# A change to a kernel

A Trainium2 kernel in raw Bass. Each change is traced through the code before it is run; then its result is given, and at the end why.

## The inputs

From the reference program:

~~~python
D_MODEL = 1024
BATCH = 1
SEQ = 1024
DEPTH = 1
DEC_BATCH = 8
DEC_SEQ = 4
PAST_LEN = 2048
PAGE_SIZE = 128
HEAD_DIM = 64
A_HEADS = 8
A_WIDTH = A_HEADS * HEAD_DIM
B_HEADS = 8
B_KV_HEADS = 2
B_GROUP = B_HEADS // B_KV_HEADS
B_WIDTH = B_HEADS * HEAD_DIM
B_KV_WIDTH = B_KV_HEADS * HEAD_DIM
MIX_WIDTH = A_WIDTH + B_WIDTH
DECAY_LORA = 64
ICLR_LORA = 64
GATE_LORA = 128
SHIFT_W = 3 * A_WIDTH + DECAY_LORA + ICLR_LORA + GATE_LORA
IN_W = SHIFT_W + B_WIDTH + 2 * B_KV_WIDTH
WINDOW = 128
ATTN_BLOCK = 128
N_GROUPS = 4
EXPERTS_PER_GROUP = 4
N_EXPERTS = N_GROUPS * EXPERTS_PER_GROUP
TOP_K_INNER = 2
EXPERT_FF = 512
MOE_BLOCK = 128
RMS_EPS = 1e-6
LNX_EPS = 64e-5
DECAY_OFFSET = 0.5
kernel_name = "hymba_rwkv7_swa_sink_hiermoe_step"
~~~

The reference program's inputs, by name, type and shape:

~~~text
x_prompt: float32 [1, 1024, 1024]
x_sample: float32 [8, 4, 1024]
state_rwkv: float32 [1, 8, 8, 64, 64]
state_shift: float32 [1, 8, 1792]
cache_win_k: float32 [1, 8, 128, 2, 64]
cache_win_v: float32 [1, 8, 128, 2, 64]
norm_mix_g: float32 [1, 1024]
w_in: float32 [1, 1024, 2560]
mu_shift: float32 [1, 1792]
w_decay0: float32 [1, 512]
w_decay_up: float32 [1, 64, 512]
w_iclr0: float32 [1, 512]
w_iclr_up: float32 [1, 64, 512]
w_gate_up: float32 [1, 128, 512]
k_k: float32 [1, 512]
k_a: float32 [1, 512]
r_k: float32 [1, 8, 64]
lnx_g: float32 [1, 512]
lnx_b: float32 [1, 512]
attn_sink: float32 [1, 8]
attn_norm_g: float32 [1, 512]
w_out: float32 [1, 1024, 1024]
norm_ffn_g: float32 [1, 1024]
w_route_group: float32 [1, 1024, 4]
b_route_group: float32 [1, 4]
w_route_expert: float32 [1, 1024, 16]
b_route_expert: float32 [1, 16]
w_exp_gate: float32 [1, 16, 1024, 512]
w_exp_up: float32 [1, 16, 1024, 512]
w_exp_down: float32 [1, 16, 512, 1024]
norm_final_g: float32 [1024]
~~~

## The kernel

This version passes the check below. Parts that the changes do not touch are left out, as marked.

~~~python
import numpy as np
import concourse.bass as bass
from concourse import mybir
from contextlib import ExitStack
F32 = mybir.dt.float32
I32 = mybir.dt.int32
U8 = mybir.dt.uint8
ALU = mybir.AluOpType
ACT = mybir.ActivationFunctionType
AX = mybir.AxisListType
P = 128
D = 1024
KB = D // P
SEQ = 1024
DB, DT = 8, 4
NS = DB * DT
TOK = SEQ + NS
HD = 64
# ... lines 19 to 26 left out
NE = NG * EPG
FF = 512
HP = AH // 2
NT = SEQ // P
# ... lines 31 to 34 left out
NTT = NT + 1
CAP = 160
ROUNDS = -(-TOK // CAP)
LV = 6
CH = 64
NC = SEQ // CH
NB_ = 2
JB = NT // NB_
DECAY = float(np.exp(-0.5))
# ... lines 44 to 50 left out
SEMS = """consts vecs_in lora_in shift_in pad_zero x0 x1 x2 x3 sumsq ms_ok std_ok h_ok hT_ps hT_ok vec_ps vec_ok w0 w1 w2 p_ps p_ok
# ... lines 52 to 56 left out
sa_pe sa_act sa_dve r_dve r_act r_pe
sv_out sv_in st_in pool sr_ok sy_out sy_in st_out ys_ps ys_ok
ln_ok fs_pe fs_dve fs_act f_mean f_yc f_sq f_var f_std f_gate f_sc f_mx wo_in x2_in g_in g_ps g_x2 g_lg
h2o0 h2o1 hot hot_ps i_ok n_rounds
xa_ps xa_ok xb_ps xb_ok gu_ps sl_ok ac_ok ya_ps yo_act yo_dve yst0 yst1 round_done passed s_ok dve_r xg0 xg1
fin """
def constants():
    i = np.arange(P)
    ident = np.eye(P)
    head_ones = (i[:, None] // HD == i[None, :] // HD) * 1.0
    strict = (i[:, None] < i[None, :]) * 1.0
    r, k = i % CH, np.arange(CH)
    m64 = np.concatenate([r[:, None] < k[None, :], r[:, None] <= k[None, :]], axis=1) * 1.0
    eye64 = np.tile(np.eye(HD), (2, 1))
    ones = np.ones((P, P))
    iota = np.tile(np.arange(CAP), (P, 1))
    tile_ = np.arange(NT + 1)
    tokid = i[:, None] + P * tile_[None, :]
    table = np.concatenate([ident, head_ones, head_ones / HD, strict, m64, eye64, ones, iota, tokid, tokid < TOK, -(TOK + i[:, None]), -4 * (TOK + P + i[:, None] % 32), i[:, None] // 32], axis=1)
    levels = []
    for lv in range(LV):
        m = 1 << lv
        low = (k[:, None] // (2 * m) == k[None, :] // (2 * m)) & (k[:, None] % (2 * m) >= m) & (k[None, :] % (2 * m) < m)
        levels += [np.tile(low, (2, 1)), np.tile(low.T, (2, 1))]
    level = np.concatenate(levels, axis=1).astype(np.float32)
    slopes = 2.0 ** (-8.0 * np.arange(1, BH + 1) / BH)
    j = np.arange(2 * P)
    dist = i[:, None] + P - j[None, :]
    ok = (dist >= 0) & (dist < WIN)
    bias = np.stack([np.where(ok, -s * dist, -1e30) for s in slopes], axis=1)
    g, b, t = i // NS, i % NS // DT, i % DT
    j = np.arange(WIN)
    dist = t[:, None] + WIN - j[None, :]
    old = np.where(dist < WIN, dist, -1)
    jb, jt = np.arange(NS) // DT, np.arange(NS) % DT
# ... lines 92 to 98 stand in the diff
VECS = ["norm_mix_g", "mu_shift", "w_decay0", "w_iclr0", "k_k", "k_a", "r_k", "lnx_g", "lnx_b", "attn_norm_g"]
VEC_ROWS = [8, 14, 4, 4, 4, 4, 4, 4, 4, 4]
def program(nc, i, o):
    ctx = ExitStack()
    with ctx:
# ... lines 104 to 107 left out
        table = sb("table", [P, sum(TABLE_W.values())])
        at, T = 0, {}
        for n in TABLE:
            T[n] = table[:, at:at + TABLE_W[n]]
            at += TABLE_W[n]
        ident = T["ident"]
        level = sb("level", [P, 2 * LV * CH], U8)
# ... lines 115 to 128 left out
        def part(at, n):
            assert at + n <= ARENA, (at, n)
            return arena[:, at:at + n]
# ... lines 132 to 137 left out
        T0 = WR0 + 3 * D
        KN0 = T0 + 5 * W1
        SH0 = KN0 + 9 * W1
        wr = part(WR0, 3 * D).rearrange("p (s b c) -> p s b c", s=3, b=KB)
        xt = part(T0, 4 * D).rearrange("p (s d) -> p s d", s=4)
        sqj = part(T0 + 4 * D, D)
# ... lines 144 to 157 left out
        NU = BKV * NT
# ... lines 159 to 162 left out
        vtok = part(A0, 1024).rearrange("p (c d) -> p c d", c=NT)
# ... lines 164 to 208 left out
        NTT = NT + 1
        MX = pT[:, 0:8, 1:1 + TOK]
        X20 = 8 * W
        X2 = part(X20, NTT * D).rearrange("p (t d) -> p t d", t=NTT)
        wo8 = part(WR0 + 6144, 8 * D).rearrange("p (b n) -> p b n", b=8)
# ... lines 214 to 219 left out
        h2 = part(VM0, 2 * D).rearrange("p (s d) -> p s d", s=2)
        sqj2 = part(WR0 + D, D)
        sqj3 = part(F0 + 8192 + D, D)
        h2T = part(VM0 + 2 * D, 2 * D).rearrange("p (s b t) -> p s b t", s=2, b=KB)
        gffn = part(WR0, D)
        wr20 = part(F0 + 8192 + 2 * D, KB * 20).rearrange("p (b n) -> p b n", b=KB)
        rbias = part(F0 + 8192 + 2 * D + 160, 20)
        R0 = F0 + 8192 + 2 * D + 180
        rt_ = {}
        for n, k in (("lg", 180), ("ga", 36), ("gb", 36), ("ohg", 36), ("prod", 144), ("leg", 36), ("oh1", 36), ("oh2", 36), ("OH1", 144), ("OH2", 144),
                     ("OHs", 144), ("tot", 144), ("rank", 144), ("cnt", 16), ("rk", 18), ("m", 9), ("gw", 9), ("m1", 9), ("m2", 9),
# ... lines 231 to 237 stand in the diff
        assert R0 + 2 * D <= ARENA, R0
        idxA = sb("idxA", [P, NE], I32)
# ... lines 240 to 246 left out
        h2_dram = nc.dram_tensor("h2_dram", [TOK, D], F32).ap()
        x_dram = nc.dram_tensor("x_dram", [TOK + CAP, D], F32).ap()
        E0 = X20 + NTT * D
        ew = part(E0, 2 * 3 * 4096)
        egate = [ew[:, n * 12288:n * 12288 + 4096].rearrange("p (b f) -> p b f", b=KB) for n in range(2)]
        eup = [ew[:, n * 12288 + 4096:n * 12288 + 8192].rearrange("p (b f) -> p b f", b=KB) for n in range(2)]
        edown = [ew[:, n * 12288 + 8192:(n + 1) * 12288].rearrange("p (b d) -> p b d", b=FF // P) for n in range(2)]
# ... lines 254 to 259 stand in the diff
        egl = part(4 * D + 2 * KB * CAP + 8 * CAP, 2 * CAP).rearrange("p (s c) -> p s c", s=2)
        Y0 = E0 + 24576
        eyA = part(Y0, 2 * D).rearrange("p (s d) -> p s d", s=2)
        assert Y0 + 2 * D <= F0 + 8192 + 2 * D + 180
        TQ = P // XB
        TD = D // TQ
        eyB = part(R0, 2 * TD).rearrange("p (s d) -> p s d", s=2)
        R0 += 2 * TD
        OHX = part(R0, 2 * NTT * 3 * NE).rearrange("p (m a e) -> p m a e", m=2 * NTT, a=3)
        R0 += 2 * NTT * 3 * NE
        wA = part(R0, NE)
        wB = part(R0 + NE, NE)
        assert R0 + 2 * NE <= ARENA
        yo = part(E0, NTT * D).rearrange("p (t d) -> p t d", t=NTT)
        x_quarters = x_dram.rearrange("r (j c) -> (r j) c", j=TQ)
        ps = ctx.enter_context(nc.psum_tensor("ps", [P, 8, 512], F32))
# ... lines 276 to 285 left out
        XL = [(0, 1), (1, 3), (3, 6), (6, NT)]
        X_IN = [16 * len(range(k, NTT, 4)) for k in range(4)]
        def toks(i):
            return P if i < NT else NS
        def cols(ap, i):
            if i < NT:
# ... lines 292 to 311 left out
        def alone(eng):
            eng.nop().then_inc(s["passed"], 1)
        @block.sync
        def _(sp):
            sp.dma_start(table[:, :], i["c_table"]).then_inc(s["consts"], 16)
            def load_x(t):
                if t >= 4:
                    sp.wait_ge(s["hT_ps"], 2 * (t - 3))
                src = i["x_prompt"][0, t * P:(t + 1) * P, :] if t < NT else i["x_sample"].rearrange("b t d -> (b t) d")
# ... lines 321 to 355 left out
            sp.dma_start(shin[:, :], i["state_shift"][0]).then_inc(s["shift_in"], 16)
# ... lines 357 to 360 left out
            sp.dma_start(levelf, i["c_level"]).then_inc(s["level_in"], 16)
            for dst, src in ((kc, "cache_win_k"), (vc, "cache_win_v")):
                sp.dma_start(dst, i[src][0].rearrange("b k v d -> k b (v d)")).then_inc(s["cache_in"], 16)
            sp.dma_start(abias, i["c_bias"]).then_inc(s["bias_in"], 16)
            sp.dma_start(sbias, i["c_sbias"]).then_inc(s["bias_in"], 16)
            sink = i["attn_sink"][0]
            sp.dma_start(sinkb, i["attn_sink"].to_broadcast([P, BH])).then_inc(s["bias_in"], 16)
            for kv in range(BKV):
                sp.dma_start(sinks[:, kv:kv + 1], sink[kv * GRP:(kv + 1) * GRP][:, None, None].to_broadcast([GRP, NS, 1])).then_inc(s["bias_in"], 16)
# ... lines 370 to 373 left out
            sp.dma_start(o["cache_win_v_prompt"][0, 0].rearrange("t v d -> t (v d)"), vtok[:, NT - 1, :]).then_inc(s["win_out"], 16)
            for n, (dst, src) in enumerate((("cache_win_k_sample", "cache_win_k"), ("cache_win_v_sample", "cache_win_v"))):
# ... lines 376 to 433 left out
            sp.dma_start(gffn, i["norm_ffn_g"].to_broadcast([P, D])).then_inc(s["g_in"], 16)
            sp.dma_start(wr20[:, :, 0:NG], i["w_route_group"][0].rearrange("(b p) n -> p b n", p=P)).then_inc(s["g_in"], 16)
            sp.dma_start(wr20[:, :, NG:NG + NE], i["w_route_expert"][0].rearrange("(b p) n -> p b n", p=P)).then_inc(s["g_in"], 16)
            sp.dma_start(rbias[:, 0:NG], i["b_route_group"].to_broadcast([P, NG])).then_inc(s["g_in"], 16)
            sp.dma_start(rbias[:, NG:NG + NE], i["b_route_expert"].to_broadcast([P, NE])).then_inc(s["g_in"], 16)
# ... lines 439 to 443 left out
            sp.dma_start(X2[:, 3, :], x_tiles[:, 3]).then_inc(s["x2_in"], 16)
            sp.wait_ge(s["f_mx"], 2 + 2 * HP)
# ... lines 446 to 451 stand in the diff
                sp.dma_start(o["state_rwkv_prompt"][0, 0, 2 * hp:2 * hp + 2].rearrange("h v k -> v h k"), Sout[hp].rearrange("v (h k) -> v h k", h=2)).then_inc(s["ptail_out"], 16)
            sp.wait_ge(s["ptail_out"], 16 * 6)
# ... lines 454 to 467 left out
            def one_round(r, later):
                if later:
# ... lines 470 to 478 left out
            with sp.Fori(1, ROUNDS) as r:
                with sp.If(rounds > r):
                    sp.wait_ge(s["round_done"], r)
                    alone(sp)
                    one_round(r, True)
            sp.wait_ge(s["round_done"], rounds)
            alone(sp)
            x_rows = x_dram[0:SEQ].rearrange("(t p) d -> p t d", p=P)
            for n, (a, b) in enumerate(XL):
                sp.dma_start(X2[:, a:b, :], x_rows[:, a:b]).then_inc(s[f"x{n}"], 16)
            sp.dma_start(X2[0:NS, NT, :], x_dram[SEQ:TOK]).then_inc(s["x3"], 16)
            for t in range(NTT):
                sp.wait_ge(s["fin"], t + 1)
                dst = o["y_prompt"][0, t * P:(t + 1) * P, :] if t < NT else o["y_sample"].rearrange("b t d -> (b t) d")
# ... lines 493 to 506 left out
        def _(pe):
# ... lines 508 to 510 left out
            pe.transpose(ps[:, 7, 0:nv], vecs_rows[:, :], ident[0:nv, 0:nv]).then_inc(s["vec_ps"], 1)
            def x_turn(t):
                pe.wait_ge(s["h_ok"], t + 1)
                n = toks(t)
                for j in range(2):
                    if t >= 2:
                        pe.wait_ge(s["hT_ok"], 2 * (t - 2) + j + 1)
                    for k in range(4):
                        last = pe.transpose(ps[:, 2 + 2 * (t % 2) + j, k * n:(k + 1) * n], xt[0:n, t % 4, (4 * j + k) * P:(4 * j + k + 1) * P],
                                            ident[0:n, 0:n])
# ... lines 521 to 538 left out
            def shift_turn():
                pe.wait_ge(s["shift_in"], 16)
                for c in range(14):
                    last = pe.transpose(ps[:, 7, P + c * DB:P + (c + 1) * DB], shin[:, c * P:(c + 1) * P], ident[0:DB, 0:DB])
                last.then_inc(s["shT_ps"], 1)
            def lora(hp):
                c = slice(hp * P, (hp + 1) * P)
                if hp == 0:
# ... lines 547 to 550 left out
                    pe.wait_ge(s["ob_ok"], NT)
# ... lines 552 to 861 left out
            def sf_turn(h, bank):
# ... lines 863 to 865 left out
                pe.transpose(ps[0:HD, bank, 0:P], NBT[h][:, chunk(NC - 1)], ident).then_inc(s["sf_ps"], 1)
            def g_mean(h, p, bank):
# ... lines 868 to 872 left out
                pe.matmul(ps[:, bank, :], T["head_mean"], YT[h][:, piece(p)], start=True, stop=True).then_inc(s["f_mean"], 1)
            def g_var(h, p, bank):
# ... lines 875 to 877 left out
                pe.matmul(ps[:, bank, :], T["head_mean"], gsq[:, piece(p)], start=True, stop=True).then_inc(s["f_var"], 1)
# ... lines 879 to 890 left out
            def y_mean():
                pe.wait_ge(s["ys_ok"], 1)
                pe.matmul(ps[:, 6, 0:P], T["head_mean"], yS.rearrange("p h t -> p (h t)"), start=True, stop=True).then_inc(s["fs_pe"], 1)
# ... lines 894 to 980 left out
            def later(b):
# ... lines 982 to 987 left out
            later(4)
            g_var(3, 0, 7)
            g_var(3, 1, 2)
            later(5)
            g_gate(3, 0, 3)
            later(6)
# ... lines 994 to 1001 left out
            for t in range(NTT):
# ... lines 1003 to 1006 left out
                for j in range(2):
                    if t >= 1:
                        pe.wait_ge(s["hT_ok"], 2 * NTT + 2 * (t - 1) + j + 1)
                    for k in range(4):
                        last = pe.transpose(ps[:, 2 + 4 * j, k * n:(k + 1) * n], h2[0:n, t % 2, (4 * j + k) * P:(4 * j + k + 1) * P], ident[0:n, 0:n])
# ... lines 1012 to 1014 left out
                    pe.wait_ge(s["g_in"], 16 * 5)
                for k in range(KB):
# ... lines 1017 to 1023 stand in the diff
                for j in range(2):
                    if not first:
                        pe.wait_ge(s["xa_ok"], 2 * g + (j - 1))
                    for k in range(4):
                        last = pe.transpose(ps[:, j, k * P:(k + 1) * P], xgA[:, a, (4 * j + k) * P:(4 * j + k + 1) * P], ident)
                    last.then_inc(s["xa_ps"], 1)
                if not first:
                    pe.wait_ge(s["xb_ok"], g)
                    alone(pe)
                for k in range(KB):
                    last = pe.transpose(ps[:, 2, k * XB:(k + 1) * XB], xgB[:, a, k * P:(k + 1) * P], ident[0:XB, 0:XB])
                last.then_inc(s["xb_ps"], 1)
            def gate_up(g, a, first):
# ... lines 1037 to 1039 left out
                for f in range(4):
                    if not (first and f < 2):
                        pe.wait_ge(s["ac_ok"], 4 * g + (f - 1))
                    for n, w in enumerate((egate, eup)):
                        for k in range(KB):
                            last = pe.matmul(ps[:, 3 + f % 2, n * CAP:(n + 1) * CAP], w[a][:, k, f * P:(f + 1) * P], xgT[:, a, k, :],
                                             start=(k == 0), stop=(k == KB - 1))
                    last.then_inc(s["gu_ps"], 1)
            def down(g, a, first):
# ... lines 1049 to 1058 left out
                for k in range(4):
                    for j in range(TQ):
                        last = pe.matmul(ps[j * XB:(j + 1) * XB, 7, 0:TD], eact[:, a, k, P:CAP], edown[a][:, k, j * TD:(j + 1) * TD],
# ... lines 1062 to 1076 stand in the diff
                turn(g0 + 1, 1, False)
                down(g0, 0, True)
                gate_up(g0 + 1, 1, False)
# ... lines 1080 to 1091 left out
            with pe.Fori(1, ROUNDS) as r:
                with pe.If(rounds > r):
                    pe.wait_ge(s["round_done"], r)
                    alone(pe)
                    one_round(r, True)
        @block.scalar
        def _(act):
# ... lines 1099 to 1104 left out
            def evict(q):
# ... lines 1106 to 1112 left out
                act.copy(pT[:, pos, a:a + m], ps[:, q % 2, 0:m]).then_inc(s["p_ok"], 1)
                if n >= 6 and g == 2:
                    act.wait_ge(s["p_ok"], q + 1)
                    c = SRC_BLOCK[pos]
                    act.copy(pT[:, pos, 1 + SEQ:W:DT + 1], shT[:, c * DB:(c + 1) * DB]).then_inc(s["prev_ok"], 1)
# ... lines 1118 to 1120 left out
            def gates(hp):
# ... lines 1122 to 1126 left out
                for g, (dst, bias) in enumerate(((tA, "w_decay0"), (tB, "w_iclr0"))):
                    for n, (a, m) in enumerate(G3B):
                        last = act.activation(dst[:, a:a + m], ps[:, 2 + 3 * g + n, 0:m], ACT.Sigmoid, bias=V[bias][:, hp:hp + 1])
# ... lines 1130 to 1147 left out
            def smp_copy(hp):
                for n in range(2):
# ... lines 1150 to 1152 left out
                    act.copy(smp[:, 3 * n:3 * n + 3, :], ps[0:NP5, 2 + n, 0:3 * P].rearrange("p (a c) -> p a c", a=3)).then_inc(s["smp_ok"], 1)
                act.wait_ge(s["ptail_ps"], hp + 1)
                for n, f in enumerate((K_, R_, V_)):
                    c = SRC_BLOCK[f(hp)]
                    last = act.copy(shout[:, c * P:(c + 1) * P], ps[0:1 + DB, 4, n * P:(n + 1) * P])
                last.then_inc(s["ptail_ok"], 1)
            def v_turned():
                act.wait_ge(s["sa_pe"], 1)
                act.copy(vtok.rearrange("p c d -> p (c d)").rearrange("p (b c) -> p b c", b=2), ps[:, 2:4, :])
                act.copy(klast, ps[:, 4, 0:P])
                act.copy(kvnew, ps[0:NS, 4, P:3 * P]).then_inc(s["sa_act"], 1)
            def a_exp(u):
# ... lines 1165 to 1167 left out
                for g in range(GRP):
                    last = act.activation(sc[:, u % 2, g, a:], sc[:, u % 2, g, a:], ACT.Exp, bias=ast[:, 4 * (u % 2) + g:4 * (u % 2) + g + 1],
                                          accum_out=ast[:, 8 + 4 * (u % 2) + g:9 + 4 * (u % 2) + g])
                last.then_inc(s["e_ok"], 1)
            def a_turned(u):
# ... lines 1173 to 1177 left out
                act.copy(pt[:, kv, :, first:, :], ps[:, 4:6, :].rearrange("p b (h k q) -> p (b h) k q", h=2, k=2)[:, :, first:, :]).then_inc(s["pt_ok"], 1)
            def a_store(t):
                act.wait_ge(s["ob_ps"], t + 1)
                act.copy(pT[:, Q_:Q_ + GRP, 1 + t * P:1 + (t + 1) * P], ps[:, 6, :].rearrange("p (g q) -> p g q", g=GRP)).then_inc(s["ob_ok"], 1)
            def s_cached(n):
                act.wait_ge(s["sa_pe"], 2 + n)
                act.copy(kcT[:, 4 * n:4 * n + 4, :].rearrange("p b k -> p (b k)"), ps[:, 7, :]).then_inc(s["sa_act"], 1)
            def s_scored(kv):
                act.wait_ge(s["sa_pe"], 4 + kv)
                act.copy(sst0[:, kv * P:(kv + 1) * P], ps[:, 7, 0:P])
                act.copy(sst1[:, kv * P:(kv + 1) * P], ps[0:NS, 7, P:2 * P]).then_inc(s["sa_act"], 1)
# ... lines 1189 to 1193 left out
            def s_turned():
                act.wait_ge(s["sa_pe"], 7)
                act.copy(spk0, ps[:, 7, 0:2 * P])
                act.copy(spk1, ps[0:NS, 7, 2 * P:4 * P]).then_inc(s["sa_act"], 1)
            def s_store():
                act.wait_ge(s["sa_pe"], 8)
                act.copy(qs[:, :], ps[:, 7, 0:P]).then_inc(s["sa_act"], 1)
# ... lines 1201 to 1221 left out
            act.copy(vecs[:, :], ps[:, 7, 0:sum(VEC_ROWS)]).then_inc(s["vec_ok"], 1)
            for t in range(1, 5):
                norm(t)
            for h in range(120):
# ... lines 1226 to 1230 left out
                elif h == 15:
                    act.wait_ge(s["shT_ps"], 1)
                    act.copy(shT[:, :], ps[:, 7, P:P + 14 * DB]).then_inc(s["shT_ok"], 1)
# ... lines 1234 to 1256 left out
            def b_root(p):
                act.wait_ge(s["f_var"], 2 * p + 2)
                act.activation(ps[:, 3, :], ps[:, 3, :], ACT.Ln, scale=1.0 / (BH * HD), bias=eps[:, 0:1]).then_inc(s["ln_ok"], 1)
                act.wait_ge(s["ln_ok"], HP + p + 1)
                act.activation(ps[:, 3, :], ps[:, 3, :], ACT.Exp, scale=-0.5).then_inc(s["f_std"], 1)
            def sf_copy(h, bank):
                act.wait_ge(s["sf_ps"], h + 1)
                act.copy(Sout[h], ps[0:HD, bank, 0:P]).then_inc(s["sf_ok"], 1)
# ... lines 1265 to 1268 left out
            def g_log(h, p, bank):
                act.wait_ge(s["f_var"], 4 + 2 * h + p + 1)
                act.activation(ps[:, bank, :], ps[:, bank, :], ACT.Ln, bias=eps[:, 1:2]).then_inc(s["ln_ok"], 1)
# ... lines 1272 to 1274 left out
            def y_copy():
                act.wait_ge(s["ys_ps"], 1)
                act.copy(yS.rearrange("p h t -> p (h t)"), ps[:, 6, 0:P]).then_inc(s["ys_ok"], 1)
# ... lines 1278 to 1281 left out
            def y_log():
                act.wait_ge(s["fs_pe"], 2)
                act.activation(grsS[:, 0:P], ps[:, 6, 0:P], ACT.Ln, bias=eps[:, 1:2])
                act.activation(grsS[:, P:P + NS], ps[:, 6, P:P + NS], ACT.Ln, scale=1.0 / (BH * HD), bias=eps[:, 0:1]).then_inc(s["fs_act"], 1)
# ... lines 1286 to 1288 left out
            for hp in range(HP):
# ... lines 1290 to 1292 left out
                for b in range(NB_):
# ... lines 1294 to 1297 left out
                    act.copy(Vt[:, b].rearrange("p j c -> p (j c)"), ps[:, 4 * b, :]).then_inc(s["rt_act"], 1)
                    act.wait_ge(s["rt_ps"], 4 * m + 3)
                    act.copy(Kt[:, b].rearrange("p j c -> p (j c)"), ps[:, 4 * b + 2, :]).then_inc(s["rt_act"], 1)
                    if m == 0:
                        act.wait_ge(s["scaled"], 2 * HP)
                    act.copy(TL[:, b], T["eye64"][:, None, :].to_broadcast([P, 2 * JB, CH])).then_inc(s["r_eye"], 1)
                    act.copy(TT[:, b], T["eye64"][:, None, :].to_broadcast([P, 2 * JB, CH])).then_inc(s["r_eye"], 1)
                for b in range(NB_):
                    m = 2 * hp + b
                    act.wait_ge(s["rg_ps"], m + 1)
                    act.copy(ZG[:, b, :, :, HD:], ps[:, 4 * b + 2:4 * b + 4, 0:JB * CH].rearrange("p u (j c) -> p u j c", j=JB)).then_inc(s["rg_ok"], 1)
# ... lines 1309 to 1311 left out
                for lv in range(1, LV):
                    for b in range(NB_):
                        act.wait_ge(s["ru_ps"], nth(hp, b, lv, LV - 1))
                        act.copy(U[:, b].rearrange("p (u j) t -> p u (j t)", u=2), ps[:, 4 * b:4 * b + 2, 0:JB * CH]).then_inc(s["ru_ok"], 1)
# ... lines 1316 to 1322 left out
                    elif hp == 1:
# ... lines 1324 to 1327 left out
                        elif lv == 5:
                            act.wait_ge(s["ptail_ps"], HP + 1)
                            act.copy(shout2, ps[0:1 + DB, 3, 0:2 * P]).then_inc(s["ptail_ok"], 1)
# ... lines 1331 to 1335 left out
                for b in range(NB_):
                    m = 2 * hp + b
                    act.wait_ge(s["rm_ps"], m + 1)
                    for u in range(2):
                        act.copy(M[:, b, u].rearrange("p j c -> p (j c)"), ps[:, 4 * b + u, :]).then_inc(s["rm_ok"], 1)
                for b in range(NB_):
                    m = 2 * hp + b
                    act.wait_ge(s["ryl_ps"], m + 1)
                    act.copy(by_chunk(YT[hp], b), ps[:, 4 * b + 2:4 * b + 4, 0:JB * CH].rearrange("p e (j t) -> p e j t", j=JB)).then_inc(s["ryl_ok"], 1)
# ... lines 1345 to 1362 left out
            for t in range(NTT):
# ... lines 1364 to 1369 left out
                act.activation(stat[0:n, 10 + t:11 + t], stat[0:n, t:t + 1], ACT.Sqrt, scale=1.0 / D, bias=eps[0:n, 0:1]).then_inc(s["std_ok"], 1)
                for j in range(2):
                    act.wait_ge(s["hT_ps"], 2 * NTT + 2 * t + j + 1)
                    if t >= 2:
                        act.wait_ge(s["g_lg"], t - 1)
                    act.copy(h2T[:, t % 2, 4 * j:4 * j + 4, 0:n], ps[:, 2 + 4 * j, 0:4 * n].rearrange("p (k c) -> p k c", k=4)).then_inc(s["hT_ok"], 1)
            act.wait_ge(s["r_dve"], 1)
# ... lines 1377 to 1382 stand in the diff
                    act.copy(xgT[:, a, 4 * j:4 * j + 4, 0:P], ps[:, j, :].rearrange("p (k c) -> p k c", k=4)).then_inc(s["xa_ok"], 1)
            def silu(g, a, first):
                for f in range(4):
# ... lines 1386 to 1388 left out
                    act.activation(egl[:, f % 2, :], ps[:, 3 + f % 2, 0:CAP], ACT.Silu).then_inc(s["sl_ok"], 1)
            def rows_out(r, e):
                g = NE * r + e
                if e >= 2:
                    act.wait_ge(s[f"yst{e % 2}"], 16 * NE * r + 32 * (e // 2))
# ... lines 1394 to 1399 stand in the diff
                    if e:
                        rows_out(r, e - 1)
                    silu(g0 + e, e % 2, e == 0)
# ... lines 1403 to 1406 left out
            with act.Fori(1, ROUNDS) as r:
                with act.If(rounds > r):
                    act.wait_ge(s["round_done"], r)
                    alone(act)
                    one_round(r, True)
            act.activation(stat[:, 40:41], eps[:, 0:1], ACT.Sqrt)
            for t in range(NTT):
                n = toks(t)
                for k, (a, b) in enumerate(XL):
# ... lines 1416 to 1419 left out
                act.activation(stat[0:n, 10 + t:11 + t], stat[0:n, t:t + 1], ACT.Sqrt, scale=1.0 / D, bias=eps[0:n, 0:1]).then_inc(s["std_ok"], 1)
        @block.vector
        def _(dve):
            chain = [0]
            def link(ins):
                chain[0] += 1
                ins.then_inc(s["dve"], 1)
                dve.wait_ge(s["dve"], chain[0])
# ... lines 1428 to 1433 left out
            def x_scale(t):
                n = toks(t)
                dve.wait_ge(s["sumsq"], t + 1)
                dve.tensor_scalar(stat[0:n, 10 + t:11 + t], stat[0:n, t:t + 1], 1.0 / D, RMS_EPS, ALU.mult, ALU.add).then_inc(s["ms_ok"], 1)
# ... lines 1438 to 1440 left out
            def x_turned(t):
# ... lines 1442 to 1444 left out
                for j in range(2):
# ... lines 1446 to 1449 left out
                    if t < NT:
                        dve.tensor_tensor(dst, src, g[:, :, None].to_broadcast([P, 4, n]), ALU.mult).then_inc(s["hT_ok"], 1)
# ... lines 1452 to 1463 left out
            def prepare(hp):
# ... lines 1465 to 1473 left out
                for c in range(NT):
                    last = dve.tensor_tensor_scan(tE[:, c * P:(c + 1) * P], T["ones"], tA[:, c * P:(c + 1) * P], 0.0, ALU.mult, ALU.add)
# ... lines 1476 to 1478 left out
                link(dve.tensor_tensor(c3, c3, gam[:, 0, hp, :][:, :, None].to_broadcast([P, NC, CH]), ALU.subtract))
# ... lines 1480 to 1482 left out
                for g, (a, m) in enumerate(G3B):
# ... lines 1484 to 1530 left out
            def a_norm(u):
# ... lines 1532 to 1537 left out
                dve.tensor_tensor(pn[:, :, a:], sc[:, b, :, a:], ast[:, 56 + 4 * b:60 + 4 * b][:, :, None].to_broadcast([P, GRP, 2 * P - a]), ALU.mult).then_inc(s["p_norm"], 1)
# ... lines 1539 to 1545 left out
            def s_norm():
# ... lines 1547 to 1549 left out
                dve.tensor_tensor(ssc, ssc, ast[:, 44:46][:, :, None].to_broadcast([P, 2, 160]), ALU.mult).then_inc(s["sa_dve"], 1)
# ... lines 1551 to 1623 left out
            def r_outer(hp, b):
# ... lines 1625 to 1629 left out
                dve.tensor_tensor(by_chunk(z_of(hp), b), src[:, 1], T["eye64"][:, None, None, :].to_broadcast([P, 2, JB, HD]), ALU.add).then_inc(s["re_ok"], 1)
            def r_states(hp, b):
# ... lines 1632 to 1634 left out
                dve.tensor_tensor(by_chunk(NBT[hp], b), ps[:, 4 * b:4 * b + 2, 0:JB * CH].rearrange("p e (j t) -> p e j t", j=JB),
                                  g[:, :, :, None].to_broadcast([P, 2, JB, HD]), ALU.mult).then_inc(s["rs_ok"], 1)
# ... lines 1637 to 1754 left out
            X = rt_
            by = lambda n, k: X[n].rearrange("p (t k) -> p t k", k=k)
            wide = lambda ap, k: ap[:, :, None].to_broadcast([P, NTT, k])
            lg = by("lg", 20)
            first4 = T["iota"][:, 0:4][:, None, :].to_broadcast([P, NTT, 4])
            def first_max(src, top, out, tmp):
                link(dve.tensor_tensor(tmp, src, wide(top, 4), ALU.is_equal))
                link(dve.scalar_tensor_tensor(out, first4, -4.0, tmp, ALU.add, ALU.mult))
                link(dve.tensor_reduce(X["den"], out, AX.X, ALU.min))
                link(dve.tensor_tensor(out, out, wide(X["den"], 4), ALU.is_equal))
            link(dve.memset(lg[:, NT, :], 0.0))
            dve.wait_ge(s["g_lg"], NTT)
            link(dve.tensor_tensor(lg[:, 0:NT, :], ps[:, 3, 0:NT * 20].rearrange("p (t k) -> p t k", k=20), rbias[:, None, :].to_broadcast([P, NT, 20]), ALU.add))
            link(dve.tensor_tensor(lg[0:NS, NT, :], ps[0:NS, 3, NT * 20:NTT * 20], rbias[0:NS, :], ALU.add))
            link(dve.tensor_reduce(X["m"], lg[:, :, 0:NG], AX.X, ALU.max))
            dve.tensor_tensor(by("ga", 4), lg[:, :, 0:NG], wide(X["m"], 4), ALU.subtract).then_inc(s["r_dve"], 1)
            first_max(lg[:, :, 0:NG], X["m"], by("ohg", 4), by("oh2", 4))
            le = lg[:, :, NG:].rearrange("p t (g j) -> p t g j", g=NG)
            pr = X["prod"].rearrange("p (t g j) -> p t g j", t=NTT, g=NG)
            leg, oh1, oh2 = by("leg", 4), by("oh1", 4), by("oh2", 4)
            link(dve.tensor_tensor(pr, le, by("ohg", 4)[:, :, :, None].to_broadcast([P, NTT, NG, EPG]), ALU.mult))
# ... lines 1776 to 1781 stand in the diff
            first_max(leg, X["m2"], oh2, by("ga", 4))
            dve.tensor_tensor(X["m2"], X["m2"], X["m1"], ALU.subtract).then_inc(s["r_dve"], 1)
            link(dve.tensor_reduce(X["gw"], by("gb", 4), AX.X, ALU.add))
            for name, oh in (("OH1", oh1), ("OH2", oh2)):
# ... lines 1786 to 1792 stand in the diff
            link(dve.tensor_tensor(X["den"], X["den"], X["gw"], ALU.mult))
            link(dve.reciprocal(wts2[:, 0, :], X["den"]))
            link(dve.tensor_tensor(wts2[:, 1, :], wts2[:, 0, :], X["m2"], ALU.mult))
            for k, name in enumerate(("OH1", "OH2")):
                ks = slice(k * NTT, (k + 1) * NTT)
# ... lines 1798 to 1811 stand in the diff
                link(dve.tensor_reduce(X["rk"][:, ks], by("prod", NE), AX.X, ALU.add))
            def turned(g, a):
                dve.wait_ge(s["xb_ps"], g + 1)
                dve.tensor_copy(xgT[:, a, :, P:CAP], ps[:, 2, 0:KB * XB].rearrange("p (k c) -> p k c", k=KB)).then_inc(s["xb_ok"], 1)
            def product(g, a):
                for f in range(4):
                    dve.wait_ge(s["sl_ok"], 4 * g + (f + 1))
                    dve.tensor_tensor(eact[:, a, f, :], egl[:, f % 2, :], ps[:, 3 + f % 2, CAP:2 * CAP], ALU.mult).then_inc(s["ac_ok"], 1)
# ... lines 1820 to 1827 left out
            def one_round(r, later):
                steps = [0]
                def again(ins):
# ... lines 1831 to 1842 stand in the diff
                again(dve.tensor_scalar(X["t16"], ps[:, 7, NE:2 * NE], -1.0, T["spareA"], ALU.add, ALU.mult))
                again(dve.tensor_tensor(X["t16"], ps[:, 7, 0:NE], X["t16"], ALU.add))
                dve.tensor_copy(rowA[:, :], X["t16"])
                again(dve.tensor_scalar(X["u16"], ps[:, 6, NE:2 * NE], -1.0, T["spareB"], ALU.add, ALU.mult))
                again(dve.scalar_tensor_tensor(X["u16"], ps[:, 6, 0:NE], float(TQ), X["u16"], ALU.mult, ALU.add))
                again(dve.tensor_scalar(X["u16"], X["u16"], T["quarter"], None, ALU.add))
# ... lines 1849 to 1861 stand in the diff
                    turned(g0 + e, e % 2)
                    if e:
                        rows_out(r, e - 1)
# ... lines 1865 to 1870 left out
            with dve.Fori(1, ROUNDS) as r:
                with dve.If(rounds > r):
                    dve.wait_ge(s["round_done"], r)
                    alone(dve)
                    one_round(r, True)
            def final(t):
# ... lines 1877 to 1883 stand in the diff
                final(t)
        @block.gpsimd
        def _(pool):
# ... lines 1887 to 1889 left out
            pool.tensor_copy(level[:, :], levelf).then_inc(s["level_ok"], 1)
# ... lines 1891 to 1897 left out
            def link(ins):
                chain[0] += 1
                ins.then_inc(s["pool"], 1)
                pool.wait_ge(s["pool"], chain[0])
# ... lines 1902 to 1911 left out
            for t in range(DT):
                row = lambda a: svv[:, t, a, :][:, None, :].to_broadcast([P, HD // 2, HD])
# ... lines 1914 to 1916 left out
                link(pool.tensor_tensor(stm, row(1), ssa[:, :, None].to_broadcast([P, HD // 2, HD]), ALU.mult))
                link(pool.tensor_tensor(sst, sst, stm, ALU.add))
                for vh in range(2):
                    q = slice(vh * HD, (vh + 1) * HD)
                    v = svv[q, t, 5, vh * (HD // 2):(vh + 1) * (HD // 2)]
                    last = pool.tensor_tensor(stm[q], svv[q, t, 2, :][:, None, :].to_broadcast([HD, HD // 2, HD]), v[:, :, None].to_broadcast([HD, HD // 2, HD]), ALU.mult)
# ... lines 1923 to 1927 left out
            def scatter(r, e):
# ... lines 1929 to 1933 left out
                alone(pool)
                for dst, src, rows in ((x_dram, eyA, rowA), (x_quarters, eyB, rowB)):
                    pool.indirect_dma_start(dst, bass.IndirectOffsetOnAxis(rows[:, e:e + 1], 0), src[:, e % 2, :], None,
                                            compute_op=ALU.add).then_inc(s[f"yst{e % 2}"], 16)
            def gather(dst, src, idx):
                return pool.indirect_dma_start(dst, None, src, bass.IndirectOffsetOnAxis(idx, 0))
# ... lines 1940 to 1951 stand in the diff
                    if e >= 3:
                        scatter(r, e - 3)
# ... lines 1954 to 1961 left out
            with pool.Fori(1, ROUNDS) as r:
                with pool.If(rounds > r):
                    pool.wait_ge(s["round_done"], r)
                    alone(pool)
                    one_round(r, True)
def kernel(**inputs):
# ... lines 1968 to 1971 left out
    for name, a in {**inputs, **constants()}.items():
        a = np.ascontiguousarray(a)
        arrays[f"in_{name}"] = a
        ins[name] = nc.dram_tensor(f"in_{name}", a.shape, mybir.dt.from_np(a.dtype), kind="ExternalInput").ap()
    shapes = {
        "y_prompt": (1, SEQ, D), "y_sample": (DB, DT, D),
# ... lines 1978 to 1987 left out
~~~

## The check

Each version is built for the chip and then run in the instruction-level simulator with its race detector on. The run must end, and the outputs must be finite and agree with the reference within bounds. A version can fail by a data race, a semaphore race, a deadlock, NaN or inf, wrong values, a read of memory that it has not written, or a refusal by the build. The simulator fills memory that was never written with NaN and refuses most reads of bytes that still belong to an earlier tile.

## Change 1, to the kernel above

~~~diff
--- before.py
+++ after.py
@@ -92,7 +92,9 @@
     new = np.where((b[:, None] == jb) & (jt[None, :] <= t[:, None]), t[:, None] - jt[None, :], -1)
     dist = np.concatenate([old, new], axis=1)
     sbias = np.stack([np.where(dist >= 0, -slopes[kv * GRP + g][:, None] * dist, -1e30) for kv in range(BKV)], axis=1)
-    return {"c_table": table.astype(np.float32), "c_level": level, "c_bias": bias.astype(np.float32),
+    e, u = np.arange(P), np.arange((NT + 1) * NE)
+    prefix = ((e[:, None] % NE == u[None, :] % NE) & (e[:, None] // NE < u[None, :] // NE)) * 1.0
+    return {"c_prefix": prefix.astype(np.float32), "c_table": table.astype(np.float32), "c_level": level, "c_bias": bias.astype(np.float32),
             "c_sbias": sbias.astype(np.float32)}
 TABLE = ["ident", "head_ones", "head_mean", "strict", "m64", "eye64", "ones", "iota", "tokid", "valid", "spareA", "spareB", "quarter"]
 TABLE_W = dict(ident=P, head_ones=P, head_mean=P, strict=P, m64=P, eye64=HD, ones=P, iota=CAP, tokid=NT + 1, valid=NT + 1, spareA=1, spareB=1, quarter=1)
@@ -231,7 +233,8 @@
                      ("den", 9), ("mc", 1), ("nr", 1), ("cmp", 1), ("t16", 16), ("u16", 16)):
             rt_[n] = part(R0, k)
             R0 += k
-        hot = part(R0, 2 * CAP).rearrange("p (s r) -> p s r", s=2)
+        slots = part(R0, CAP)
+        tcol = part(R0 + CAP, 1)
         R0 += 2 * CAP
         gfin = part(R0, D)
         R0 += D
@@ -254,6 +257,9 @@
         XB = CAP - P
         xgA = part(0, 2 * D).rearrange("p (s d) -> p s d", s=2)
         xgB = part(2 * D, 2 * D).rearrange("p (s d) -> p s d", s=2)[0:XB]
+        hot = part(4 * D, 2 * NTT * CAP).rearrange("p (m r) -> p m r", m=2 * NTT)
+        HOTS = [(0, 2), (2, 6), (6, 10), (10, 14), (14, 18)]
+        NHOT = len(HOTS) + 2
         xgT = part(4 * D, 2 * KB * CAP).rearrange("p (s b c) -> p s b c", s=2, b=KB)
         eact = part(4 * D + 2 * KB * CAP, 2 * 4 * CAP).rearrange("p (s f c) -> p s f c", s=2, f=4)
         assert 4 * D + 2 * KB * CAP + 10 * CAP <= X20
@@ -446,6 +452,7 @@
             sp.wait_ge(s["x2_in"], 32)
             sp.dma_start(X2[:, 4:NT, :], x_tiles[:, 4:NT]).then_inc(s["x2_in"], 16)
             sp.dma_start(X2[0:NS, NT, :], i["x_sample"].rearrange("b t d -> (b t) d")).then_inc(s["x2_in"], 16)
+            sp.dma_start(rt_["tot"], i["c_prefix"]).then_inc(s["shift_in"], 16)
             sp.dma_start(gfin, i["norm_final_g"][None, :].to_broadcast([P, D])).then_inc(s["shift_in"], 16)
             sp.wait_ge(s["sf_ok"], HP)
             for hp in range(HP):
@@ -1017,7 +1024,11 @@
                     last = pe.matmul(ps[0:n, 3, t * 20:(t + 1) * 20], h2T[:, t % 2, k, 0:n], wr20[:, k, :], start=(k == 0), stop=(k == KB - 1))
                 last.then_inc(s["g_lg"], 1)
             pe.wait_ge(s["r_dve"], 3)
-            pe.matmul(ps[:, 7, 0:NTT * NE], T["strict"], rt_["OHs"], start=True, stop=True)
+            pe.matmul(ps[:, 6, 0:1], rt_["OHs"][:, 0:P], T["ones"][:, 0:1], start=True, stop=True).then_inc(s["r_pe"], 1)
+            pe.matmul(ps[:, 7, 0:NTT * NE], T["strict"], rt_["OHs"], start=True, stop=False)
+            pe.wait_ge(s["r_act"], 3)
+            pe.wait_ge(s["shift_in"], 48)
+            pe.matmul(ps[:, 7, 0:NTT * NE], tcol.to_broadcast([P, P]), rt_["tot"], start=False, stop=True).then_inc(s["r_pe"], 1)
             pe.matmul(ps[:, 7, NTT * NE:2 * NTT * NE], T["ones"], rt_["OHs"], start=True, stop=True).then_inc(s["r_pe"], 1)
             def turn(g, a, first):
                 pe.wait_ge(s[f"xg{a}"], 16 * g + (32 - 16 * a))
@@ -1062,15 +1073,26 @@
                                          start=(k == 0), stop=(k == 3), tile_position=(0, j * XB))
                 last.then_inc(s["ya_ps"], 1)
             def one_round(r, later):
-                for m in range(2 * NTT):
-                    pe.wait_ge(s["hot"], 2 * NTT * r + m + 1)
-                    rhs = OHX[:, m].rearrange("p a e -> p (a e)")
-                    pe.matmul(ps[:, 7, 0:3 * NE], hot[:, m % 2, 0:P], rhs, start=(m == 0), stop=(m == 2 * NTT - 1))
+                for k, (a, b) in enumerate(HOTS):
+                    pe.wait_ge(s["hot"], NHOT * r + k + 1)
+                    for m in range(a, b):
+                        c = HD * (m % 2)
+                        last = pe.matmul(ps[c:c + 3 * NE, 5, 0:CAP], OHX[:, m].rearrange("p a e -> p (a e)"), hot[:, m, :],
+                                         start=(m < 2), stop=(m >= 2 * NTT - 2), tile_position=(0, c))
+                last.then_inc(s["hot_ps"], 1)
+                pe.wait_ge(s["hot"], NHOT * r + NHOT)
+                if not later:
+                    pe.wait_ge(s["r_act"], 4)
+                for c in (0, HD):
+                    rows, eye = slots[c:c + 3 * NE], ident[c:c + 3 * NE, c:c + 3 * NE]
+                    last = pe.matmul(ps[:, 7, 0:3 * NE], rows[:, 0:P], eye, start=(c == 0), stop=(c > 0), tile_position=(c, 0))
+                last.then_inc(s["hot_ps"], 1)
+                for c in (0, HD):
+                    rows, eye = slots[c:c + 3 * NE], ident[c:c + 3 * NE, c:c + 3 * NE]
                     for j in range(TQ):
-                        last = pe.matmul(ps[j * XB:(j + 1) * XB, 6, 0:3 * NE], hot[:, m % 2, P:CAP], rhs,
-                                         start=(m == 0), stop=(m == 2 * NTT - 1), tile_position=(0, j * XB))
-                    last.then_inc(s["hot_ps"], 1)
-                pe.wait_ge(s["i_ok"], r + 1)
+                        last = pe.matmul(ps[j * XB:(j + 1) * XB, 6, 0:3 * NE], rows[:, P:CAP], eye, start=(c == 0), stop=(c > 0), tile_position=(c, j * XB))
+                last.then_inc(s["hot_ps"], 1)
+                pe.wait_ge(s["i_ok"], 2 * r + 2)
                 g0 = NE * r
                 turn(g0, 0, True)
                 gate_up(g0, 0, True)
@@ -1377,6 +1399,10 @@
             act.activation(rt_["gb"], rt_["ga"], ACT.Exp).then_inc(s["r_act"], 1)
             act.wait_ge(s["r_dve"], 2)
             act.activation(rt_["m2"], rt_["m2"], ACT.Exp).then_inc(s["r_act"], 1)
+            act.wait_ge(s["r_pe"], 1)
+            act.copy(tcol, ps[:, 6, 0:1]).then_inc(s["r_act"], 1)
+            act.wait_ge(s["r_pe"], 3)
+            act.copy(rt_["rank"], ps[:, 7, NTT * NE:2 * NTT * NE]).then_inc(s["r_act"], 1)
             def turned(g, a):
                 for j in range(2):
                     act.wait_ge(s["xa_ps"], 2 * g + (j + 1))
@@ -1394,6 +1420,8 @@
                 act.wait_ge(s["ya_ps"], 3 * g + 1)
                 act.activation(eyA[:, e % 2, 0:512], ps[:, 5, :], ACT.Copy, scale=wA[:, e:e + 1]).then_inc(s["yo_act"], 1)
             def one_round(r, later):
+                act.wait_ge(s["hot_ps"], 3 * r + 1)
+                act.copy(slots[HD:HD + 3 * NE, :], ps[HD:HD + 3 * NE, 5, 0:CAP]).then_inc(s["hot"], 1)
                 g0 = NE * r
                 for e in range(NE):
                     turned(g0 + e, e % 2)
@@ -1776,6 +1804,7 @@
             link(dve.tensor_reduce(leg, pr.rearrange("p t g j -> p t j g"), AX.X, ALU.add))
             link(dve.tensor_reduce(X["m1"], leg, AX.X, ALU.max))
             first_max(leg, X["m1"], oh1, oh2)
+            link(dve.tensor_tensor(by("ohg", 4), by("ohg", 4), wide(T["valid"], 4), ALU.mult))
             link(dve.scalar_tensor_tensor(leg, oh1, -1e30, leg, ALU.mult, ALU.add))
             link(dve.tensor_reduce(X["m2"], leg, AX.X, ALU.max))
             dve.wait_ge(s["r_act"], 1)
@@ -1786,7 +1815,6 @@
                 O = X[name].rearrange("p (t g j) -> p t g j", t=NTT, g=NG)
                 link(dve.tensor_tensor(O, by("ohg", 4)[:, :, :, None].to_broadcast([P, NTT, NG, EPG]),
                                        oh[:, :, None, :].to_broadcast([P, NTT, NG, EPG]), ALU.mult))
-                link(dve.tensor_tensor(by(name, NE), by(name, NE), wide(T["valid"], NE), ALU.mult))
             dve.tensor_tensor(X["OHs"], X["OH1"], X["OH2"], ALU.add).then_inc(s["r_dve"], 1)
             dve.wait_ge(s["r_act"], 2)
             link(dve.tensor_scalar(X["den"], X["m2"], 1.0, None, ALU.add))
@@ -1798,14 +1826,8 @@
                 dve.tensor_tensor(OHX[:, ks, 0], by(name, NE), wide(T["tokid"], NE), ALU.mult)
                 dve.tensor_copy(OHX[:, ks, 1], by(name, NE))
                 link(dve.tensor_tensor(OHX[:, ks, 2], by(name, NE), wide(wts2[:, k, :], NE), ALU.mult))
-            dve.wait_ge(s["r_pe"], 1)
-            link(dve.tensor_copy(X["rank"], ps[:, 7, 0:NTT * NE]))
-            link(dve.tensor_copy(X["tot"], ps[:, 7, NTT * NE:2 * NTT * NE]))
-            rank, tot = by("rank", NE), by("tot", NE)
-            link(dve.memset(X["cnt"], 0.0))
-            for t in range(NTT):
-                link(dve.tensor_tensor(rank[:, t, :], rank[:, t, :], X["cnt"], ALU.add))
-                link(dve.tensor_tensor(X["cnt"], X["cnt"], tot[:, t, :], ALU.add))
+            dve.wait_ge(s["r_pe"], 2)
+            rank = ps[:, 7, 0:NTT * NE].rearrange("p (t e) -> p t e", e=NE)
             for k, name in enumerate(("OH1", "OH2")):
                 ks = slice(k * NTT, (k + 1) * NTT)
                 link(dve.tensor_tensor(by("prod", NE), by(name, NE), rank, ALU.mult))
@@ -1831,12 +1853,15 @@
                     steps[0] += 1
                     ins.then_inc(s["dve_r"], 1)
                     dve.wait_ge(s["dve_r"], STEPS * r + steps[0])
-                for m in range(2 * NTT):
-                    if m >= 2:
-                        dve.wait_ge(s["hot_ps"], 2 * NTT * r + m - 1)
-                    dve.tensor_scalar(hot[:, m % 2, :], T["iota"], X["rk"][:, m:m + 1], None, ALU.is_equal).then_inc(s["hot"], 1)
-                dve.wait_ge(s["hot_ps"], 2 * NTT * r + 2 * NTT)
-                dve.tensor_copy(idxA[:, :], ps[:, 7, 0:NE])
+                for a, b in HOTS:
+                    n = b - a
+                    dve.tensor_tensor(hot[:, a:b, :], T["iota"][:, None, :].to_broadcast([P, n, CAP]), X["rk"][:, a:b][:, :, None].to_broadcast([P, n, CAP]),
+                                      ALU.is_equal).then_inc(s["hot"], 1)
+                dve.wait_ge(s["hot_ps"], 3 * r + 1)
+                dve.tensor_copy(slots[0:3 * NE, :], ps[0:3 * NE, 5, 0:CAP]).then_inc(s["hot"], 1)
+                dve.wait_ge(s["hot_ps"], 3 * r + 2)
+                dve.tensor_copy(idxA[:, :], ps[:, 7, 0:NE]).then_inc(s["i_ok"], 1)
+                dve.wait_ge(s["hot_ps"], 3 * r + 3)
                 dve.tensor_copy(idxB[0:XB, :], ps[0:XB, 6, 0:NE]).then_inc(s["i_ok"], 1)
                 dve.tensor_copy(wA, ps[:, 7, 2 * NE:3 * NE])
                 dve.tensor_copy(wB, ps[:, 6, 2 * NE:3 * NE])
@@ -1849,13 +1874,15 @@
                 again(dve.tensor_copy(rowB[:, :], X["u16"]))
                 dve.nop().then_inc(s["s_ok"], 1)
                 if not later:
+                    dve.wait_ge(s["r_act"], 4)
+                    link(dve.tensor_reduce(X["cnt"], X["rank"].rearrange("p (t e) -> p e t", e=NE), AX.X, ALU.add))
                     link(dve.tensor_reduce(X["mc"], X["cnt"], AX.X, ALU.max))
                     link(dve.memset(X["nr"], 1.0))
                     for j in range(1, ROUNDS):
                         link(dve.tensor_scalar(X["cmp"], X["mc"], float(CAP * j), None, ALU.is_gt))
                         link(dve.tensor_tensor(X["nr"], X["nr"], X["cmp"], ALU.add))
                     dve.tensor_copy(nround[:, :], X["nr"]).then_inc(s["n_rounds"], 1)
-                dve.wait_ge(s["hot"], 2 * NTT * r + 2 * NTT)
+                dve.wait_ge(s["hot"], NHOT * r + NHOT)
                 again(dve.tensor_scalar(X["rk"], X["rk"], float(-CAP), None, ALU.add))
                 g0 = NE * r
                 for e in range(NE):
@@ -1877,7 +1904,7 @@
                 n = toks(t)
                 dve.wait_ge(s["std_ok"], 2 * NTT + t + 1)
                 if t == 0:
-                    dve.wait_ge(s["shift_in"], 32)
+                    dve.wait_ge(s["shift_in"], 48)
                 link(dve.reciprocal(stat[0:n, 20 + t:21 + t], stat[0:n, 10 + t:11 + t]))
                 dve.scalar_tensor_tensor(yo[0:n, t, :], X2[0:n, t, :], stat[0:n, 20 + t:21 + t], gfin[0:n, :], ALU.mult, ALU.mult).then_inc(s["fin"], 1)
             for t in range(NTT):
@@ -1940,12 +1967,15 @@
             pool.wait_ge(s["h2o0"], 32 * 5)
             pool.wait_ge(s["h2o1"], 32 * 4)
             def one_round(r, later):
-                pool.wait_ge(s["i_ok"], r + 1)
+                pool.wait_ge(s["i_ok"], 2 * r + 1)
                 for e in range(NE):
                     if e >= 2:
                         pool.wait_ge(s["xb_ps"], NE * r + (e - 1))
                     alone(pool)
                     gather(xgA[:, e % 2, :], h2_dram, idxA[:, e:e + 1]).then_inc(s[f"xg{e % 2}"], 16)
+                    if e == 0:
+                        pool.wait_ge(s["i_ok"], 2 * r + 2)
+                        alone(pool)
                     gather(xgB[:, e % 2, :], h2_dram, idxB[0:XB, e:e + 1]).then_inc(s[f"xg{e % 2}"], 16)
                     if e == 2:
                         pool.wait_ge(s["s_ok"], r + 1)
~~~

### Trace

1. The hunks, in order:
 - `constants()` gains `c_prefix`, shape [128,144].
 - The old `hot` (2*CAP columns) becomes `slots` (CAP columns) and `tcol` (1 column).
 - `hot` moves to arena column 4*D with 18 slots. `HOTS` has five ranges and `NHOT` is 7.
 - SP loads `rt_["tot"]` from `c_prefix` on `shift_in`, ahead of `gfin`.
 - PE ranking: totals go to bank 6 column 0, an accumulating pair to bank 7 columns 0:144, and tile totals to bank 7 columns 144:288. `r_pe` gets three increments.
 - PE `one_round`: swapped operands into bank 5, then two-part turns of `slots` into banks 7 and 6. `hot_ps` counts 3 a round.
 - ACT: `tcol`, `rank` and the upper half of `slots`.
 - DVE: `valid` is applied to `ohg`, ranks are read from PSUM, one-hots come in groups, and `cnt` comes from a reduce.
 - `final` waits for `shift_in` 48. Pool splits its `i_ok` wait in two.

2. Does the prefix arithmetic hold? `OHs[:,0:P]` as stationary against a column of ones gives out[m] = sum over p of OHs[p,m], the totals of tiles 0 to 7. `tcol.to_broadcast([P,P])` against `prefix` gives, for column u, the sum of tcol[e] with the same expert and an earlier tile. For u=0 it is 0. For u=70 (tile 4, expert 6) it takes e=6,22,38,54. For u=143 it takes e=15,31,...,127, all eight earlier tiles. Added to the strict product, this is the old rank.

3. Does masking `ohg` change the routing? `pr` and `leg` were formed before the new line. Afterwards `ohg` is read in the product that forms `O`. Tile 8 rows at or above 32 become zero in OH1 and OH2. `link` orders the write. This closes.

4. The DMA into `tot`: DVE no longer writes it, and PE waits for `shift_in` 48. The sources are shin 16, tot 16 and gfin 16, so 48 is the full total and partial completions cannot meet it. The lines showing which earlier buffer occupied that range are left out. The printed order places the load after the `f_mx` wait, right beside `gfin`, so no fault is shown.

5. Ranking semaphores: PE waits for `r_dve` 3, then increments `r_pe` to 1. ACT, having brought `r_act` to 2, waits for `r_pe` 1 and copies `tcol`, giving `r_act` 3. PE waits for 3 and `shift_in` 48, accumulates and gives `r_pe` 2. The ones matmul gives 3. ACT waits for 3, copies `rank` and gives `r_act` 4. There is no cycle and each threshold has one meeting increment.

6. Accumulation in bank 7: the group 0:144 starts and stops before the matmul on 144:288 starts. The PSUM page of the Trainium skill says a starting matmul clears the bits of the whole bank but not its data. The finished ranks survive, so the values are right.

7. Who touches bank 7 together? DVE now does `dve.wait_ge(s["r_pe"], 2)` and then `link(dve.tensor_tensor(X["prod"]..., rank, ALU.mult))`, with `rank = ps[:, 7, 0:NTT * NE]...`. The increment to 2 belongs to the accumulating matmul. PE next issues `pe.matmul(ps[:, 7, NTT * NE:2 * NTT * NE], T["ones"], ...)` with no wait between. It writes 144 columns on all 128 partitions of bank 7. DVE's first read is released exactly as that write begins. Could anything hold DVE until 3? The printed neighbours hold no such wait before the rank reads: the next is `hot_ps` 1, after the ranks and the one-hots of `one_round`. The bytes are disjoint, 0:144 against 144:288, but the Trainium skill's PSUM page says two engines in one bank and quadrant collide whatever the address. The removed code incremented `r_pe` once, on the second of the two matmuls, so its read came after both. This suspicion does not close.

8. The same bank has a second pair. ACT, after `r_pe` 3, runs `act.copy(rt_["rank"], ps[:, 7, NTT * NE:2 * NTT * NE])`, while DVE may still be in the OH1 or OH2 product reading bank 7. Neither waits for the other. ACT read with DVE read on one bank and quadrant is named as a collision by that page.

9. One-hot buffer: columns 4096 to 4096+2880=6976 cover `xgT` (4096 to 6656) and the first 320 columns of `eact`. ACT's `xgT` write waits for `xa_ps`, issued by PE after all the hot matmuls, and matmuls complete in order. DVE's part waits for `xb_ps`. The next round's one-hots follow `round_done`. This closes.

10. `hot` counts: five DVE groups, then DVE `slots` and ACT `slots`, give 7. In round 0 PE waits for 1,2,3,4,5 and then 7. In round 1 it waits for 8..12 and 14. The two copies are released only by `hot_ps` 3r+1, so neither can stand in for a group increment. `hot_ps` reaches 1,2,3, then 4,5,6.

11. Bank 5: even m writes partitions 0:48 and odd m writes 64:112. m=0 and 1 start, m=16 and 17 stop. The starts clear separate quadrant pairs. DVE reads 0:48 and ACT 64:112, in different quadrants, after the last matmul. This closes.

12. Turning `slots`: at c=0 the stationary rows are 0:48, and at c=64 they are 64:112, with `tile_position=(c, 0)`. Both write `ps[:, 7, 0:3 * NE]` back to back, adding. Bank 6 does likewise for four column tiles. Are these different row tiles in one bank and quadrant? Yes: row tile 0 and row tile 64, with no wait between. The PSUM page warns that such writes raise the collision error, and it requires software ordering. PE's in-order completion does not keep overlapping row tiles apart. This is a second place of the same kind, later than step 7. The arithmetic of the sum itself is right.

13. WAR on bank 7 in round 0: PE waits for `r_act` 4, so the rank copy has ended. DVE's rank reads precede its one-hots. This closes.

14. Index handoff: `i_ok` becomes 2r+1 after `idxA` and 2r+2 after `idxB`. Pool gathers `xgA` after the first and waits for the second before reading `idxB`. The `xg0` and `xg1` counts are unchanged. DVE reads bank 7 while PE writes bank 6, which are different banks.

15. `cnt` is reduced from `rank` as [P,16,9] over tiles into 16 values, after `r_act` 4. The totals include tile 8. The round count is unchanged.

16. Weighing: the values, counts and aliasing hold. The first fault met is the bank 7 overlap of step 7, where DVE is released at `r_pe` 2 directly against the PE write that brings 3. Nothing orders the two, and the overlap is near certain on any schedule. Step 8 follows it, then the row-tile pair of step 12. The remaining doubt is whether the detector works by bank or by bytes, since the bytes are disjoint. The forecast is a PSUM bank conflict reported as a data race.

Verdict before the run: it fails with a data race (chance of passing: 32 in 100).

### Result

The version failed with a data race.

~~~text
PsumBankConflict: PSUM bank conflict (core 0): DVE READ(ps) and the earlier Activation READ(ps) both use PSUM bank 7, partitions 0-31, and nothing orders them: the earlier instruction is Activation instruction #459 and engine DVE is only synchronized with Activation instructions through #458.
Prior Instruction I-7987 : ACT TensorCopy wait:S[r_pe]>=3 out=[dt.float32@arena_set+45612:[[49580, 128], [1, 144]]] in=[dt.float32@ps_set+3728:[[4096, 128], [1, 144]]]  update:S[r_act]++1
Current Instruction I-10407 : DVE TensorTensor wait:S[r_pe]>=2 out=[dt.float32@arena_set+44784:[[49580, 128], [1, 144]]] in=[dt.float32@arena_set+45036:[[49580, 128], [1, 144]], dt.float32@ps_set+3584:[[4096, 128], [1, 144]]] op=AluOpType.mult  update:S[dve]++1
~~~

## Trying a fix

Steps 7 and 8 found this. DVE `I-10407`, released at `r_pe` 2, and ACT `I-7987`, at `r_pe` 3, read bank 7 unordered. `r_act` 4 orders both PE and ACT before DVE. Step 12's row-tile pairs need completion waits too.

~~~diff
--- before.py
+++ after.py
@@ -1087,4 +1087,7 @@
                     rows, eye = slots[c:c + 3 * NE], ident[c:c + 3 * NE, c:c + 3 * NE]
                     last = pe.matmul(ps[:, 7, 0:3 * NE], rows[:, 0:P], eye, start=(c == 0), stop=(c > 0), tile_position=(c, 0))
+                    if c == 0:
+                        last.then_inc(s["r_pe"], 1)
+                        pe.wait_ge(s["r_pe"], 2 * r + 4)
                 last.then_inc(s["hot_ps"], 1)
                 for c in (0, HD):
@@ -1092,4 +1095,7 @@
                     for j in range(TQ):
                         last = pe.matmul(ps[j * XB:(j + 1) * XB, 6, 0:3 * NE], rows[:, P:CAP], eye, start=(c == 0), stop=(c > 0), tile_position=(c, j * XB))
+                    if c == 0:
+                        last.then_inc(s["r_pe"], 1)
+                        pe.wait_ge(s["r_pe"], 2 * r + 5)
                 last.then_inc(s["hot_ps"], 1)
                 pe.wait_ge(s["i_ok"], 2 * r + 2)
@@ -1827,5 +1833,5 @@
                 dve.tensor_copy(OHX[:, ks, 1], by(name, NE))
                 link(dve.tensor_tensor(OHX[:, ks, 2], by(name, NE), wide(wts2[:, k, :], NE), ALU.mult))
-            dve.wait_ge(s["r_pe"], 2)
+            dve.wait_ge(s["r_act"], 4)
             rank = ps[:, 7, 0:NTT * NE].rearrange("p (t e) -> p t e", e=NE)
             for k, name in enumerate(("OH1", "OH2")):
~~~

`r_act` 4 comes from the ACT copy, itself after `r_pe` 3, so DVE's reads follow every bank 7 access; DVE gives `r_dve` 3 beforehand, so no cycle forms. `r_pe` stands at 3 before the rounds and gains two in each, matching thresholds `2 * r + 4` and `2 * r + 5`. PE passes `r_act` 4 before adding more, so ACT's wait stays clear. The remaining risk is a later fault hidden by the first, such as the reuse of columns for `hot` or `tot`. Chance of passing: 77 in 100.

The patched version passed the check.

The run confirms that `r_act` 4 ends the reported conflict; the patched version was not run on a chip. The patch cures the fault, but gives up DVE's rank products beside the `T["ones"]` matmul and ACT's copy, and any row-tile overlap. The `r_pe` waits between row tiles were not tested alone. "DVE's reads follow every bank 7 access" is too wide: the turned `slots` are written there later. The printed lines suggest another mend, which was not run: the `T["ones"]` product could go to bank 6, whose column 0 ACT has read by `r_act` 3, so that DVE and ACT would read different banks.

## Why change 1 failed

The deciding rule is in the message and in the Trainium skill's PSUM page: unordered accesses by two engines to one bank and quadrant conflict, two reads included. Before the change DVE alone read both halves of the bank, in its own order, after one increment on the later matmul. A chip can be harmed: where the reads overlap, that page gives PSUM_COLLISION and wrong read data. Whether they overlap on a chip was not run.

The trace in hindsight. Step 8 names the reported pair; step 7 found the early release behind it. Step 16 is false in "near certain on any schedule": the message calls ACT's copy, released by the PE write's own increment, the earlier access, so here that write had completed before DVE's read. Its "first fault met" is therefore the ACT read of step 8, not the PE write. That PE pair was unordered but is not reported.

The result settles step 16's doubt: the check goes by bank, not bytes. The failing run reported nothing on step 12's row-tile pairs, and the patched version orders them, so no run shows whether the check would refuse them. Step 4 rested on left-out lines for the earlier use of `tot`.

To carry over. When a reader of a PSUM bank is released sooner, or part of its reading moves to another engine, list every other engine's read and write of that bank and quadrant, whatever the columns, and find the wait that orders each against that reader.
